# A change to a kernel

A Trainium2 kernel in raw Bass. Each change is traced through the code before it is run; then its result is given, and at the end why.

## The inputs

From the reference program:

~~~python
D_MODEL = 2048
BATCH = 1
SEQ = 512
DEPTH = 1
DEC_BATCH = 8
DEC_SEQ = 4
PAST_LEN = 4096
PAGE_SIZE = 128
D_MIX = D_MODEL
D_GLA = D_MIX // 2
GLA_HEADS = 4
GLA_DK = D_GLA // 2 // GLA_HEADS
GLA_DV = D_GLA // GLA_HEADS
GLA_RANK = 16
GLA_TAU = 16.0
GLA_CHUNK = 64
D_CONV = D_MIX // 4
CONV_W = 3
D_CM = D_MIX // 4
CM_HEADS = 4
CM_HD = D_CM // CM_HEADS
CM_CHUNK = 128
D_FF = ((8 * D_MODEL + 3 * 256 - 1) // (3 * 256)) * 256
EPS = 1e-6
IN_SIZES = (GLA_HEADS * GLA_DK, GLA_HEADS * GLA_DK, D_GLA, D_GLA, GLA_RANK,
            D_CONV, D_CONV, D_CONV, D_CM, D_CM)
D_IN = sum(IN_SIZES)
kernel_name = "hybrid_gla_shortconv_chunkmlp_step"
_drawn_inputs = setup_inputs
def setup_inputs(seed: int = 0) -> dict:
    key = jax.random.key(seed)
    ks = jax.random.split(key, 24)
    nrm = lambda k, s: jax.random.normal(k, s, dtype=jnp.float32)
    return {
        "x_prompt": nrm(ks[0], (BATCH, SEQ, D_MODEL)),
        "x_sample": nrm(ks[1], (DEC_BATCH, DEC_SEQ, D_MODEL)),
        "state_gla": nrm(ks[2], (DEPTH, DEC_BATCH, GLA_HEADS, GLA_DK, GLA_DV)),
        "state_conv": nrm(ks[3], (DEPTH, DEC_BATCH, CONV_W - 1, D_CONV)),
        "norm1_g": 1.0 + 0.05 * nrm(ks[4], (DEPTH, D_MODEL)),
        "w_in": nrm(ks[5], (DEPTH, D_MODEL, D_IN)) * D_MODEL ** -0.5,
        "w_a2": nrm(ks[6], (DEPTH, GLA_RANK, GLA_HEADS * GLA_DK)) * GLA_RANK ** -0.5,
        "b_a": 0.1 * nrm(ks[7], (DEPTH, GLA_HEADS * GLA_DK)),
        "gla_g": 1.0 + 0.05 * nrm(ks[8], (DEPTH, D_GLA)),
        "conv_w": nrm(ks[9], (DEPTH, CONV_W, D_CONV)) * CONV_W ** -0.5,
        "conv_b": 0.01 * nrm(ks[10], (DEPTH, D_CONV)),
        "cm_ln_g": 1.0 + 0.05 * nrm(ks[11], (DEPTH, D_CM)),
        "cm_ln_b": 0.01 * nrm(ks[12], (DEPTH, D_CM)),
        "cm_ws": 0.1 * nrm(ks[13], (DEPTH, CM_HEADS, CM_CHUNK, CM_CHUNK)),
        "cm_bs": 1.0 + 0.1 * nrm(ks[14], (DEPTH, CM_HEADS, CM_CHUNK)),
        "w_out": nrm(ks[15], (DEPTH, D_MIX, D_MODEL)) * D_MIX ** -0.5,
        "norm2_g": 1.0 + 0.05 * nrm(ks[16], (DEPTH, D_MODEL)),
        "w_gate": nrm(ks[17], (DEPTH, D_MODEL, D_FF)) * D_MODEL ** -0.5,
        "w_up": nrm(ks[18], (DEPTH, D_MODEL, D_FF)) * D_MODEL ** -0.5,
        "w_down": nrm(ks[19], (DEPTH, D_FF, D_MODEL)) * D_FF ** -0.5,
        "final_g": 1.0 + 0.05 * nrm(ks[20], (D_MODEL,)),
    }
def setup_inputs(seed=0):
    import zlib
    import numpy as np
    out = dict(_drawn_inputs(seed))
    spreads = {}
    factors = {'gla_g': 3.239, 'conv_b': 8.0, 'cm_ln_b': 5.759, 'cm_bs': 3.194, 'norm2_g': 2.826}
    for name, (base, spread) in spreads.items():
        noise = np.random.default_rng([zlib.crc32(name.encode()), seed]).standard_normal(out[name].shape)
        drawn = base * np.exp(spread * noise) if base else spread * noise
        out[name] = __import__('jax').numpy.asarray(drawn.astype(out[name].dtype))
    for name, factor in factors.items():
        out[name] = (out[name] * factor).astype(out[name].dtype)
    return out
~~~

## The kernel

This version passes the check below. Parts that the changes do not touch are left out, as marked.

~~~python
from contextlib import ExitStack
import concourse.bass as bass
from concourse import mybir
F32 = mybir.dt.float32
F32R = mybir.dt.float32r
I32 = mybir.dt.int32
ALU = mybir.AluOpType
ACT = mybir.ActivationFunctionType
P = 128
D = 2048
KT = D // P
TP = 512
DB, DS = 8, 4
TS = DB * DS
T = TP + TS
QB = P + DS
TH = T // 2
HEADS, DK, DV, RANK = 4, 128, 256, 16
# ... lines 19 to 22 left out
FT = DFF // P
EPS = 1e-6
T_Q, T_CV, T_CONV, T_CU, T_R, N_IN = 1, 17, 21, 33, 37, 45
HK = KT // 2
# ... lines 27 to 31 left out
NP = 7
NQ = 6
HQ = 6
Q_ORDER = (0, 1, 2, 3, 4, None, 5, 6)
NPQ = len(Q_ORDER)
# ... lines 37 to 40 left out
HP = HK // 2
PAIRS_H = (3, 3, 4, 4, 4, 4)
PAIR_AT = tuple(sum(PAIRS_H[:c]) for c in range(len(PAIRS_H)))
NCH = len(PAIRS_H)
BATCHES = KT // 4
C_B = C_OUT + NP * BATCHES
C_ST = C_B + KT
NS = FT + NCH * BATCHES
HID_FORM = (0, 3, 6, 1, 4, 2, 5)
TAIL = NS - BATCHES
C11, C22, C12, C21 = range(4)
PARTS = ((0, 1), (1, 1), (0, 0), (1, 0))
LAST_ORDER = (0, 1, 2, 5, 4, 3, 6)
# ... lines 54 to 56 left out
GROUPS = ((0, 2), (2, 4), (4, 6))
VAR1_AT = 8
VT_AT = tuple(C_T + i for i in range(3))
Z_AT = (C_T + 3, C_T + 6)
B_AT = tuple(C_T + 8 + 2 * i for i in range(5))
KDT_AT = C_T + 18
QS_AT = tuple(C_T + 20 + i for i in range(8))
MU_AT, VAR_CM_AT, VVT_AT, ZC_AT = C_T + 19, C_T + 21, C_T + 28, (C_T + 30, C_T + 32)
S_AT = (C_T + 25, C_T + 29, C_T + 32) + tuple(C_T + 33 + 2 * i for i in range(7))
# ... lines 66 to 75 stand in the diff
V_KINDS = A_KINDS + ("kdt", "zc", "qs")
def mixer_plan():
    plan = {}
    for kind, places in (("var1", (VAR1_AT,)), ("z", Z_AT), ("b", B_AT), ("kdt", (KDT_AT,)), ("qs", QS_AT),
                         ("mu", (MU_AT,)), ("var_cm", (VAR_CM_AT,)), ("vvt", (VVT_AT,)), ("zc", ZC_AT), ("vt", VT_AT),
                         ("p", P_AT), ("s", S_AT), ("on", ON_AT)):
        for i, c in enumerate(places):
            plan.setdefault(c, []).append((kind, i))
    order = [piece for c in sorted(plan) for piece in plan[c]]
    return plan, order
# ... lines 86 to 93 left out
def build(nc, xT, w_alr, w_in, w_kv, w_kc, w_oa, w_out, w_gu, w_d4, w_d3, vecs, wa2, wm, wsbd, bs, s0, cbuf, ident, tri, maskA, maskS,
          bmask, yT, gla_p, gla_s, conv_o, cmv):
    with ExitStack() as ctx:
        def sb(name, shape, dt=F32):
            return ctx.enter_context(nc.sbuf_tensor(name, shape, dt))
        def sem(name):
            return ctx.enter_context(nc.semaphore(name))
        vec = sb("vec", [P, NV])
        idn = sb("idn", [P, P])
        onesf = sb("onesf", [P, P])
        rstd = sb("rstd", [P, T])
        tmp = sb("tmp", [P, 2, T])
# ... lines 106 to 110 left out
        with nc.sbuf_tensor("y_first", [P, 4, HK, TH], F32) as y_first:
# ... lines 112 to 118 left out
        trunk = sb("trunk", [P, KT, T])
        with nc.sbuf_tensor("y_second", [P, 4, HK, TH], F32) as y_second:
# ... lines 121 to 149 left out
        S = sb("S", [P, HEADS, DV])
# ... lines 151 to 167 left out
        trf = trunk[:].rearrange("p k t -> p (k t)")
# ... lines 169 to 179 left out
        bsb = S[:].rearrange("p h e -> p (h e)")[:, 512:1024]
        kdf = kd[:].rearrange("p j d -> p (j d)")
        alr = alr_b[0:2 * RANK + 1, :]
        wa2s = kdf[0:2 * RANK + 1, T:T + HEADS * DK]
# ... lines 184 to 191 stand in the diff
        g23 = ctx.enter_context(nc.psum_tensor("g23", [P, 2, 512], F32))
        g = [g01[:, 0, :], g01[:, 1, :], g23[:, 0, :], g23[:, 1, :]]
        w_11, w_21 = w_raw[:, 0, :], w_raw[:, 1, :]
        pa, pb, pc, pd = acc[1], acc[0], g01, g23
# ... lines 196 to 198 left out
        hid = tmp[:].rearrange("p a t -> p (a t)").rearrange("p (b t) -> p b t", b=4)
# ... lines 200 to 204 left out
        sq4 = [b.rearrange("p (q t) -> p q t", q=2) for b in (tmp[:, 0, :], tmp[:, 1, :], gate, up)]
        form_hi = (sg_hi[:, 0], opf_hi[:, 0], opf_hi[:, 1], sg_hi[:, 1], opf_hi[:, 2], sg_hi[:, 2], opf_hi[:, 3])
        form_lo = (sg_lo[:, 0], opf_lo[:, 0], opf_lo[:, 1], sg_lo[:, 1], opf_lo[:, 2], sg_lo[:, 2], opf_lo[:, 3])
        mg = mxf[:, HK * T:].rearrange("p (i b t) -> p i b t", i=HP, b=4)
        ta_hi, ta_lo = ([o[:, f // 2, HP * (f % 2):HP * (f % 2) + HP] for f in range(4)] for o in (opf_hi, opf_lo))
# ... lines 210 to 212 left out
        y_out = [[y[:, f, 0:HP, :] for f in range(4)] for y in (y_first, y_second)]
# ... lines 214 to 236 left out
        chunk_done = sem("chunk_done")
# ... lines 238 to 288 left out
        var_done = sem("var_done")
# ... lines 290 to 305 left out
        seeded_d = sem("seeded_d")
        c_read = sem("c_read")
# ... lines 308 to 314 left out
        hf_out = sem("hf_out")
        form_in = [sem(f"form_in{i}") for i in range(NP)]
        y_done = sem("y_done")
        y_scaled = sem("y_scaled")
# ... lines 319 to 328 stand in the diff
        plan, order = mixer_plan()
        def number(piece):
            return order.index(piece) + 1
        def parts(kinds, piece):
            return sum(p[0] in kinds for p in order[:number(piece)])
# ... lines 334 to 350 left out
        def done(n):
            return C_ST + n + 1
# ... lines 353 to 382 left out
        def _(sp):
# ... lines 384 to 388 left out
            def load_x(i):
                sp.dma_start(trunk[:, 2 * i:2 * i + 2, :], xT[:, 2 * i:2 * i + 2, :]).then_inc(x_in[i], 16)
            sp.dma_start(vec[:], vecs).then_inc(consts_in, 16)
# ... lines 392 to 420 left out
            def load_s0(i, again=0):
# ... lines 422 to 425 left out
                else:
                    sp.wait_ge(chunk_done, C_T)
                sp.dma_start(S0[:, i % 2, :], s0_dram(s0, i)).then_inc(s0_in[i % 2], 16)
            def load_kv_block(s, j):
                if s == 0:
# ... lines 431 to 433 left out
                    else:
                        sp.wait_ge(chunk_done, 4)
# ... lines 436 to 458 left out
            for c in range(C_T, C_OUT):
                if c == C_T + 6:
                    sp.wait_ge(chunk_done, C_T)
# ... lines 462 to 476 left out
                if c == P_AT[-1] + 10:
                    sp.wait_ge(post_v, parts(V_KINDS, ("p", PAIRS - 1)))
                    sp.dma_start(gla_p.rearrange("h d e -> d h e"), S[:]).then_inc(stored, 16)
                    for i in range(4):
                        sp.dma_start(trunk[:, 4 * i:4 * i + 4, :], xT[:, 4 * i:4 * i + 4, :]).then_inc(x_back, 16)
# ... lines 482 to 495 left out
            def load_block(s, j):
# ... lines 497 to 502 left out
                if s == 0:
                    if j < 2:
                        sp.wait_ge(hi_ready, C_ST - 3 + j)
                        sp.wait_ge(lo_ready, C_ST - 3 + j)
# ... lines 507 to 530 left out
            def load_h(b):
                sp.dma_start(trunk[:, 4 * b:4 * b + 4, :], h_dram[:, 4 * b:4 * b + 4, :]).then_inc(h_in[b], 16)
# ... lines 533 to 566 left out
            for p, j in enumerate((0, 2, None, None, None, None, None)):
                sp.wait_ge(chunk_done, done(last + p))
# ... lines 569 to 571 left out
            for s in range(FT + 1, NS):
# ... lines 573 to 583 left out
                        load_form(1, p)
                if c == 1 and b == 0:
                    load_form(1, 5)
                    load_form(1, 6)
                if b and 0 < c < NCH - 1:
# ... lines 589 to 595 stand in the diff
                    sp.dma_start(yT[:, a, k:k + 2, :], y_out[a][k // HP][:, k % HP:k % HP + 2, :])\
                        .then_inc(stored, 16)
            sp.wait_ge(stored, 16 * (1 + 1 + KT))
            sp.wait_ge(cmv_out, 16)
# ... lines 600 to 602 left out
        def _(pool):
            nc.gpsimd.memset(one[:], 0.0).then_inc(zeroed, 1)
            pool.wait_ge(zeroed, 1)
            nc.gpsimd.memset(onesf[:], 1.0).then_inc(zeroed, 1)
# ... lines 607 to 615 left out
            w3 = wmm.rearrange("p (h t) -> p h t", h=4)
            nc.gpsimd.affine_select(out=w3, in_=w3, compare_op=ALU.is_ge, fill=0.0, base=0,
                                    pattern=[[0, 4], [1, P]], channel_multiplier=-1).then_inc(zeroed, 1)
            pool.wait_ge(zeroed, 6)
# ... lines 620 to 627 stand in the diff
                                            ALU.mult).then_inc(out_p, 1)
        @block.scalar
        def _(act):
            own, took = Count(), Count()
            def chain(ins):
                ins.then_inc(a_own, 1)
                act.wait_ge(a_own, own.up())
            def load_tables(function):
                chain(nc.scalar.activation(one[:], one[:], function))
            def take():
                act.wait_ge(v_to_a, took.up())
            def split_hi(c, slot):
                act.wait_ge(w_landed[slot % RAW], landed(c, slot))
                if not isinstance(c, int) or c >= 6:
                    act.wait_ge(chunk_done, c - 3)
                nc.scalar.copy(w_hi[:, slot % RING, :], w_raw[:, slot % RAW, :]).then_inc(hi_ready, 1)
            act.wait_ge(zeroed, 1)
            load_tables(ACT.Sqrt)
# ... lines 646 to 649 left out
            for k in range(KT):
                act.wait_ge(x_in[k // 2], 16)
                nc.scalar.mul(op_hi[:, k, :], trunk[:, k, :], vec[:, V_G1 + k:V_G1 + k + 1]).then_inc(op_h, 1)
# ... lines 653 to 660 left out
            def t_hi_kv(i):
                at, end = GROUPS[i]
                act.wait_ge(kvt_made, 3 * (i + 1))
                nc.scalar.copy(th[:, :, at:end, :], xg[:, at:end, :, :].rearrange("p i b t -> p b i t")).then_inc(kvt_h, 1)
            act.wait_ge(alr_w, 1)
            for k in range(KT):
                if k >= 2:
                    act.wait_ge(sq_add, k - 1)
                nc.scalar.activation(tmp[:, k % 2, :], trunk[:, k, :], ACT.Square).then_inc(sq_done, 1)
                if k < 2 * HQ:
                    act.wait_ge(op_rdy, k + 1)
                    nc.scalar.mul(trunk[:, k, :], trunk[:, k, :], vec[:, V_G1 + k:V_G1 + k + 1]).then_inc(x_scaled, 1)
                if k == HK:
                    split_hi(6, 6)
                    act.wait_ge(chunk_done, 4)
# ... lines 676 to 679 left out
                if k == 13:
                    act.wait_ge(chunk_done, 6)
# ... lines 682 to 692 left out
            def gate_tile(i, function):
                take()
                nc.scalar.activation(tmp[:, i % 2, :], tmp[:, i % 2, :], function).then_inc(silu_r, 1)
# ... lines 696 to 698 left out
            def post(kind, i):
# ... lines 700 to 706 left out
                elif kind == "z":
                    js = range(4) if i == 0 else (4,)
# ... lines 709 to 719 left out
                elif kind == "b":
                    w = 4 * (P if i < 4 else TS)
                    nc.scalar.activation(ex_p[:, 0:w], g[0][:, 0:w], ACT.Exp).then_inc(a_to_v, 1)
                    nc.scalar.activation(ex_n[:, 0:w], g[0][:, 0:w], ACT.Exp, scale=-1.0).then_inc(a_to_v, 1)
# ... lines 724 to 808 left out
            def seed_d_kv(s):
                side = slice(s % 2, s % 2 + 1)
                bank_read_kv(s, C21)
                nc.scalar.copy(pd[:, side, 0:TH], pb[:, side, 0:TH]).then_inc(seeded_d_kv, 1)
            def kv_block_hi(s, pos):
                n, side, idx = NPQ * s + pos, slice(s % 2, s % 2 + 1), Q_ORDER[pos]
# ... lines 815 to 933 left out
            def block_hi(s, idx, copied=False):
# ... lines 935 to 937 left out
                which = product_at(s, idx)
                if which in (0, 3):
                    act.wait_ge(blk_in[which], 16 * (s + 1))
                elif which == 6:
                    wait_22(act, s)
                else:
                    act.wait_ge(s_made, 4 * s + (0, 1, 2, 0, 3, 4, 0)[which])
                src = block_of(s, which)
                w = columns(s)
                nc.scalar.copy(w_hi[:, (C_ST + n) % RING, 0:w], src[:, 0:w]).then_inc(hi_ready, 1)
# ... lines 948 to 959 left out
            def finish(m):
                act.wait_ge(y_done, m // 4 + 1)
                if m < 2:
                    act.wait_ge(hsq_add, KT + 2)
                square(trunk[:, m, :], KT + m)
                if m < KT - 8:
                    finish_gain(m)
            def finish_gain(m):
                nc.scalar.mul(trunk[:, m, :], trunk[:, m, :], vec[:, V_GF + m:V_GF + m + 1]).then_inc(y_scaled, 1)
            def part_of(i):
                return rows(BATCHES - 1)[:, :, PARTS[i][0], PARTS[i][1], :]
            def part_square(i):
                act.wait_ge(y_part, i + 1)
                if i < 2:
                    act.wait_ge(hsq_add, 2 * KT - 3 + i)
                nc.scalar.activation(sq4[i], part_of(i), ACT.Square).then_inc(part_sq, 1)
            def part_gain(i):
                act.wait_ge(part_sq, i + 1)
                for q in range(2):
                    m = KT - 4 + 2 * q + PARTS[i][0]
                    nc.scalar.mul(part_of(i)[:, q, :], part_of(i)[:, q, :], vec[:, V_GF + m:V_GF + m + 1])\
                        .then_inc(y_scaled, 1)
# ... lines 982 to 993 left out
            act.wait_ge(chunk_done, done_a(NP * BATCHES - 3))
            act.wait_ge(ca_read, 4 * (BATCHES - 1))
            seed_da(BATCHES - 1)
            for c in range(C_B + 1, C_B + 4):
                act.wait_ge(chunk_done, c - 3)
                split_hi(c, c)
            for c in range(C_B, C_ST):
                act.wait_ge(chunk_done, c + 1)
# ... lines 1002 to 1034 left out
            def std():
                act.wait_ge(var_done, 1)
                for a, t in enumerate((pc, pd)):
                    last = nc.scalar.activation(rstd[:, a * TH:(a + 1) * TH], t[:, 1, 0:TH], ACT.Sqrt, bias=EPS,
                                                scale=1.0 / D)
                last.then_inc(std_done, 1)
            for s in range(1, NS - 1):
                for idx in range(NP):
# ... lines 1043 to 1052 left out
                        if idx == 5 and s % 2 == 0:
                            hidden_single_hi(s - 1)
                    if s == FT + 1 and idx == 0:
                        hidden_t_hi(s - 2)
                    if s == FT + 2 * BATCHES and idx == NP - 1:
# ... lines 1058 to 1100 stand in the diff
                w_h = w_hi[:, slot % RING, j * P:(j + 1) * P]
                w_l = w_lo[:, slot % RING, j * P:(j + 1) * P]
                for n, (w, x) in enumerate(((w_h, rhs_hi), (w_h, rhs_lo), (w_l, rhs_hi))):
                    for a in range(2):
# ... lines 1105 to 1107 left out
            def chunk(c, slot, t, par, ks, start, stop, rhs_hi=op_hi, rhs_lo=op_lo, ready=None):
# ... lines 1109 to 1112 left out
                for j, k in enumerate(ks):
                    if ready is not None:
                        ready(k)
                    last = products(par, slot, j, k, start and j == 0, stop and j == len(ks) - 1, rhs_hi, rhs_lo)
                last.then_inc(chunk_done, 1)
            pe.wait_ge(zeroed, 2)
            for _ in range(WARM):
                nc.tensor.matmul(g01[:, 0, 0:P], onesf[:], onesf[:], start=True, stop=True)
            pe.wait_ge(alr_w, 1)
            def alr_products(k):
                pe.wait_ge(op_rdy, k + 1)
                for n, x in enumerate((op_hi, op_lo)):
                    for a in range(2):
                        mm = nc.tensor.matmul(g23[:, a, 0:TH], alw[:, k, :], x[:, k, a * TH:(a + 1) * TH],
                                              start=(k == 0 and n == 0), stop=(k == KT - 1 and n == 1))
                        if k == KT - 1 and n == 1:
                            mm.then_inc(chunk_done, 1)
# ... lines 1130 to 1133 left out
            for k in range(KT):
# ... lines 1135 to 1140 left out
                if k % HK == HK - 1:
                    mm.then_inc(chunk_done, 1)
# ... lines 1143 to 1160 left out
            def piece(kind, i):
# ... lines 1162 to 1249 left out
                elif kind == "qs":
                    h, half = i // 2, i % 2
# ... lines 1252 to 1258 left out
                elif kind == "s":
# ... lines 1260 to 1269 left out
                    if i >= 2:
                        n = i - 2
                        h, half = n // 2, n % 2
# ... lines 1273 to 1280 left out
            def tile_half(c):
                t, half = tile_of(c), c % 2
# ... lines 1283 to 1285 left out
            def kv_product(s, pos):
                n, side, idx = NPQ * s + pos, s % 2, Q_ORDER[pos]
# ... lines 1288 to 1290 left out
                if idx is None:
                    for bank, m, a in ((pa, 0, 0), (pc, 0, 1), (pb, 1, 1), (pd, 1, 0)):
# ... lines 1293 to 1296 left out
                        for j in range(KT - 2 * HQ):
                            at, k = (m * (KT - 2 * HQ) + j) * P, 2 * HQ + j
# ... lines 1299 to 1333 left out
            def mix_product(s, idx):
# ... lines 1335 to 1338 left out
                for q in range(2):
                    out = banks[idx][:, q, 0:TH]
                    for j in range(HP):
                        at = (q * HP + j) * P
# ... lines 1343 to 1347 left out
                last.then_inc(chunk_done, 1)
            pe.wait_ge(fa_rdy, 1)
            for s in range(BATCHES):
                for idx in range(NP):
# ... lines 1352 to 1357 left out
                    elif idx == 0:
                        pe.wait_ge(ca_read, 4 * (s - 1) + C11 + 1)
                    elif idx == 1 and s:
                        pe.wait_ge(ca_read, 4 * (s - 1) + C12 + 1)
# ... lines 1362 to 1373 left out
            with pe.Fori(0, KT // 4) as i:
                for s in range(4):
                    pe.wait_ge(ca_read, 4 * (BATCHES - 1) + (C11, C22)[s % 2] + 1)
                    chunk(i * 4 + (C_B + s), C_B + s, i * 4 + (N_IN + s), N_IN + s, range(HK, KT), True, True)
            def product(c, n, sides, h, e=0, ready=None, which=None, ends=True):
                slot, idx = (C_ST + n) % RING, n % NP if which is None else which
                pe.wait_ge(hi_ready, c - 1)
                fresh = idx < 2
                for q in sides:
                    out = banks[idx][:, q, 0:TH]
                    if idx in BACKWARD:
                        out = out[:, ::-1]
                    at = q * h if n >= NP * FT else 0
                    for j in range(h):
                        if ready is not None:
                            ready(j)
                        w_h = w_hi[:, slot, (at + j) * P:(at + j + 1) * P]
                        x_h, x_l = form_hi[idx][:, e + j, :], form_lo[idx][:, e + j, :]
                        if idx in BACKWARD:
                            x_h, x_l = x_h[:, ::-1], x_l[:, ::-1]
                        for i, x in enumerate((x_h, x_l)):
                            nc.tensor.matmul(out, w_h, x, start=fresh and j == 0 and i == 0, stop=False,
                                             skip_group_check=True)
                    if q == sides[0]:
                        pe.wait_ge(lo_ready, c - 1)
                    for j in range(h):
                        w_l, x_h = w_lo[:, slot, (at + j) * P:(at + j + 1) * P], form_hi[idx][:, e + j, :]
                        if idx in BACKWARD:
                            x_h = x_h[:, ::-1]
                        last = nc.tensor.matmul(out, w_l, x_h, start=False, stop=j == h - 1, skip_group_check=True)
                if ends:
                    last.then_inc(chunk_done, 1)
            def quad(c, n, s, first=False, second=False):
                side = (n // NP) % 2
                for idx in range(NP):
                    ready = None
                    if idx == 0:
                        pe.wait_ge(c_read, s * 4 + C11 + 1)
# ... lines 1412 to 1417 left out
                    elif idx == 1 and not first:
                        pe.wait_ge(c_read, s * 4 + C12 + 1)
# ... lines 1420 to 1425 left out
                    elif idx == 6:
                        pe.wait_ge(seeded_d, s + 1)
# ... lines 1428 to 1441 left out
                    if first and idx == 0:
                        pe.wait_ge(hi_ready, C_ST - 1)
# ... lines 1444 to 1447 left out
                    if first and idx == NP - 1:
# ... lines 1449 to 1452 left out
                        last.then_inc(var_done, 1)
            for q in range(4):
                quad(C_ST + NP * q, NP * q, q, first=q == 0, second=q == 1)
            with pe.Fori(1, FT // 4) as i:
                for q in range(4):
                    quad(i * (4 * NP) + (C_ST + NP * q), NP * q, i * 4 + q)
            for s in range(FT, NS - 1):
                ch, b = divmod(s - FT, BATCHES)
                for idx in range(NP):
                    if idx == 0:
                        pe.wait_ge(c_read, 4 * s + C11 + 5)
                    elif idx == 1:
                        pe.wait_ge(c_read, 4 * s + C12 + 5)
# ... lines 1466 to 1469 left out
                    elif idx == 5:
                        pe.wait_ge(p5_out, s + 1)
                    elif idx == 6:
                        pe.wait_ge(seeded_d, s + 1)
# ... lines 1474 to 1495 stand in the diff
                if pos == 0:
                    pe.wait_ge(c_read, 4 * (NS - 1) + C11 + 5)
                elif pos == 1:
                    pe.wait_ge(c_read, 4 * (NS - 1) + C12 + 5)
                elif pos == 2:
                    pe.wait_ge(seeded, NS)
                elif pos == 3:
                    pe.wait_ge(p5_out, NS)
# ... lines 1504 to 1527 stand in the diff
            def chain(ins):
                ins.then_inc(v_own, 1)
                dve.wait_ge(v_own, own.up())
            def take():
# ... lines 1532 to 1538 left out
            def op_lo_scaled(k, n, gcol):
                dve.wait_ge(op_h, n)
                nc.vector.scalar_tensor_tensor(out=op_lo[:, k, :], in0=trunk[:, k, :], scalar=vec[:, gcol:gcol + 1],
                                               in1=f32(op_hi[:, k, :]), op0=ALU.mult, op1=ALU.subtract)\
# ... lines 1543 to 1557 left out
            def t_made_kv(i):
                at, end = GROUPS[i]
# ... lines 1560 to 1567 left out
            def t_lo_kv(i):
                at, end = GROUPS[i]
                dve.wait_ge(kvt_h, i + 1)
                nc.vector.tensor_tensor(tl[:, :, at:end, :], xg[:, at:end, :, :].rearrange("p i b t -> p b i t"),
                                        f32(th[:, :, at:end, :]), ALU.subtract).then_inc(kvt_rdy, 1)
            for k in range(KT):
                dve.wait_ge(sq_done, k + 1)
                if k == 0:
                    nc.vector.tensor_copy(rstd[:], tmp[:, 0, :]).then_inc(sq_add, 1)
                else:
                    dve.wait_ge(sq_add, k)
                    nc.vector.tensor_tensor(rstd[:], rstd[:], tmp[:, k % 2, :], ALU.add).then_inc(sq_add, 1)
# ... lines 1580 to 1630 left out
            def mask_kd(n):
                h, half = n // 2, n % 2
# ... lines 1633 to 1639 left out
            def post(kind, i):
# ... lines 1641 to 1657 left out
                elif kind == "b":
# ... lines 1659 to 1671 left out
                    ends = ex_p[:, 0:4 * w].rearrange("p (h n l) -> p h n l", h=HEADS, n=n)[:, :, :, lc - 1]
# ... lines 1673 to 1759 left out
                elif kind == "s":
# ... lines 1761 to 1772 left out
                    else:
                        n = i - 2
                        h, half = n // 2, n % 2
# ... lines 1776 to 1942 left out
            def mix_outputs(s, piece):
                y = rows(s)
                dve.wait_ge(chunk_done, done_a(NP * s + (3, 4, 5, 6)[piece]))
                if piece == C11:
                    out, bank = y[:, :, 0, 0, :], pa
                elif piece == C22:
                    dve.wait_ge(seeded_da, s + 1)
                    out, bank = y[:, :, 1, 1, :], pb
                elif piece == C12:
                    out, bank = y[:, :, 0, 1, :], pc
                else:
                    out, bank = y[:, :, 1, 0, :], pd
# ... lines 1955 to 2046 left out
            def add_square(n):
                before = n + 1 if n < KT else n + 2
                dve.wait_ge(hsq_done, n + 1)
                dve.wait_ge(hsq_add, before)
                nc.vector.tensor_tensor(rstd[:], rstd[:], tmp[:, n % 2, :], ALU.add).then_inc(hsq_add, 1)
# ... lines 2052 to 2081 left out
            def block_lo(s, idx):
                n = NP * s + idx
                src = block_of(s, product_at(s, idx))
                w, slot = columns(s), (C_ST + n) % RING
                dve.wait_ge(hi_ready, split(n))
                nc.vector.tensor_tensor(w_lo[:, slot, 0:w], src[:, 0:w], f32(w_hi[:, slot, 0:w]), ALU.subtract)\
                    .then_inc(lo_ready, 1)
            def sum_block(s, i):
                w = columns(s)
                if i == 0:
                    dve.wait_ge(blk_in[1], 16 * (s + 1))
                    wait_22(dve, s)
                    if s:
                        dve.wait_ge(lo_ready, split(NP * s - 2))
                    out, x, y, op = w_s, w_21, home_22(s), ALU.add
                elif i == 1:
                    dve.wait_ge(lo_ready, split(NP * s + 1))
                    out, x, y, op = w_s, w_s, w_11, ALU.subtract
                elif i == 2 and s > FT:
                    dve.wait_ge(hid_done, FT)
                    dve.wait_ge(lo_ready, split(NP * (s - 1) + 4))
                    out, x, y, op = w_t, w_11, w_21, ALU.subtract
                elif i == 2:
                    out, x, y, op = w_11, w_11, w_21, ALU.subtract
                else:
                    dve.wait_ge(blk_in[3], 16 * (s + 1))
                    dve.wait_ge(lo_ready, split(NP * s + 2))
                    out, x, y, op = w_s, w_12, w_s, ALU.subtract
                nc.vector.tensor_tensor(out[:, 0:w], x[:, 0:w], y[:, 0:w], op).then_inc(s_made, 1)
            def summands(s):
                y = rows((s - FT) % BATCHES)
                dve.wait_ge(c_read, 8 + 4 * s + (C21 + 1 if s < TAIL else C22 + 1 if s < NS - 1 else 0))
                dve.wait_ge(u2_out, s + 1)
                dve.wait_ge(p5_out, s + 1)
                nc.vector.tensor_tensor(y[:, :, :, 1, :], y[:, :, :, 1, :], up_sb, ALU.add).then_inc(summed, 1)
                dve.wait_ge(summed, s - FT + 1)
            def outputs(s, piece):
# ... lines 2119 to 2162 left out
                else:
                    nc.vector.tensor_tensor(y[:, :, 1, 0, :], y[:, :, 1, 0, :], pd[:, :, 0:TH], ALU.add)\
                        .then_inc(c_read, 1)
                    if TAIL <= s < NS - 1:
                        dve.wait_ge(c_read, 8 + 4 * s + C21 + 1)
                        dve.nop().then_inc(y_done, 1)
                if s == NS - 1:
                    dve.wait_ge(c_read, 8 + 4 * s + (C12, C22, C11, C21).index(piece) + 1)
                    dve.nop().then_inc(y_part, 1)
            def hidden(q):
                dve.wait_ge(gate_act, q + 1)
                dve.wait_ge(c_read, 8 + 4 * q + C21 + 1)
                nc.vector.tensor_tensor(hid[:, 2 * (q % 2):2 * (q % 2) + 2, :], two(gate),
                                        two(up), ALU.mult).then_inc(hid_done, 1)
# ... lines 2177 to 2185 left out
            nc.vector.memset(rstd[:], 0.0).then_inc(hsq_add, 1)
# ... lines 2187 to 2228 left out
            for c in range(C_B, C_ST):
                dve.wait_ge(chunk_done, c + 1)
                m = c - C_B
                residual(m)
                if m == KT - 2:
                    dve.wait_ge(acc_free, N_IN + KT - 1)
                    dve.nop().then_inc(c_read, 1)
# ... lines 2236 to 2264 left out
            dve.nop().then_inc(c_read, 7)
# ... lines 2266 to 2274 left out
            add_square(KT - 3)
            block_lo(0, 5)
            block_lo(0, 6)
            form_t_lo(3, 0, HK, 9)
            add_square(KT - 2)
            add_square(KT - 1)
            block_lo(1, 0)
            sum_block(1, 0)
            block_lo(1, 1)
            sum_block(1, 1)
            sum_block(1, 2)
            block_lo(1, 2)
            block_lo(1, 3)
            sum_block(1, 3)
            block_lo(1, 4)
            block_lo(1, 5)
            outputs(0, C11)
            block_lo(1, 6)
            outputs(0, C22)
# ... lines 2294 to 2300 stand in the diff
                    if idx == 1:
# ... lines 2302 to 2310 stand in the diff
                            hidden_t_lo(s - 2)
                        outputs(s - 1, C22)
                        sum_block(s, 0)
                        if s > TAIL:
                            summands(s - 1)
                    if idx == 1:
                        sum_block(s, 1)
# ... lines 2318 to 2324 stand in the diff
                    if idx == 5 and s <= FT and s % 2 == 0:
                        hidden_forms(s - 1)
                    if s > TAIL and idx >= 4:
                        add_square(KT + 4 * (s - 1 - TAIL) + idx - 4)
                    if s > TAIL + 1 and idx == 0:
                        add_square(KT + 4 * (s - 1 - TAIL) - 1)
                    if s == FT + 2 and idx == NP - 1:
                        nc.vector.memset(rstd[:], 0.0).then_inc(hsq_add, 1)
            def add_part(i):
                half = rstd[:, PARTS[i][1] * TH:(PARTS[i][1] + 1) * TH]
# ... lines 2335 to 2373 stand in the diff
        ("conv_o", (P, 4, 2 + 2 * DB)), ("cmv", (P, 4, TS)))
def kernel(**inputs):
    import numpy as np
    import concourse.bacc as bacc
# ... lines 2378 to 2384 left out
    x = np.concatenate([a["x_prompt"].reshape(TP, D), a["x_sample"].reshape(TS, D)])
    w = a["w_in"][0]
    parts, at = [], 0
    for n in (HEADS * DK, HEADS * DK, HEADS * DV, HEADS * DV, RANK, 512, 512, 512, 512, 512):
        parts.append(w[:, at:at + n])
        at += n
# ... lines 2391 to 2454 left out
~~~

## The check

Each version is built for the chip and then run in the instruction-level simulator with its race detector on. The run must end, and the outputs must be finite and agree with the reference within bounds. A version can fail by a data race, a semaphore race, a deadlock, NaN or inf, wrong values, a read of memory that it has not written, or a refusal by the build. The simulator fills memory that was never written with NaN and refuses most reads of bytes that still belong to an earlier tile. The race detector takes semaphore waits and drains, with what follows from them, as order. Queue order serves between TensorE's matmuls and transposes, except in the row-tile case below; on another engine it does not order a compute instruction's write after an earlier compute instruction's read, whatever the distance. It also counts as data races, when nothing orders them, two engines on one PSUM bank and 32-partition quadrant, reads included; two matmuls from different row tiles of one tiling mode into one bank and quadrant; and two Pool instructions in which different Q7 cores both read or both write the same 16 partitions, the cores being counted from each operand's start partition. A wait on an engine's compute instruction covers its earlier compute instructions. Most reads of SBUF or PSUM bytes last written under another tensor's name are refused, padding included.

## Change 1, to the kernel above

~~~diff
--- before.py
+++ after.py
@@ -66,10 +66,8 @@
 P_AT = tuple(C_T + 34 + 2 * i for i in range(4))
 OSQ_AT = C_T + 40
 ON_AT = tuple(C_T + 42 + 2 * i for i in range(4))
-BLOCKS = tuple((a * TH + at, skip, w) for a in range(2)
-               for at, skip, w in ((0, 0, P), (P, 0, P), (TH - P, 3 * P - TH, TH - 2 * P)))
 WARM = 18
-NV_OUT = 12
+NV_OUT = 10
 SPLIT_AT = {1: 2, 3: 3, 10: 4, 15: 5}
 V_G1, V_G2, V_GF, V_GLA, V_CW, V_CB, V_LG, V_LB, NV = 0, 16, 32, 48, 56, 68, 72, 76, 80
 A_KINDS = ("var1", "vt", "z", "b", "mu", "var_cm", "vvt", "p", "s", "on")
@@ -184,8 +182,6 @@
         q_first = zp[:, 2:2 + T]
         osq = kdf[:, 0:2 * T].rearrange("p (a t) -> p a t", a=2)
         orstd = kdf[:, 2 * T:3 * T]
-        colf = vec[:, V_G1:V_G1 + len(BLOCKS)]
-        diag = tmp[:].rearrange("p a t -> p (a t)")[:, 0:len(BLOCKS) * P]
         al_raw = tmp[:].rearrange("p a t -> p (a t)")[:, 0:KT * RANK]
         acc = [ctx.enter_context(nc.psum_tensor(f"acc{i}", [P, 2, 512], F32)) for i in range(2)]
         g01 = ctx.enter_context(nc.psum_tensor("g01", [P, 2, 512], F32))
@@ -319,10 +315,8 @@
         y_part = sem("y_part")
         part_sq = sem("part_sq")
         part_add = sem("part_add")
-        std_col = sem("std_col")
-        diagonals = sem("diagonals")
-        factor_psum = sem("factor_psum")
-        factor_copy = sem("factor_copy")
+        std_row = sem("std_row")
+        factor = sem("factor")
         out_v = sem("out_v")
         out_p = sem("out_p")
         stored = sem("stored")
@@ -589,7 +583,7 @@
                     for p in ((0, 1, 2), (3, 4), (5, 6))[b - 1]:
                         sp.wait_ge(chunk_done, done(NP * (FT + BATCHES * c) - NP + p))
                         load_form(c + 1, p)
-            for a, order in ((1, (0, 2, 12, 4, 14, 6, 8, 10)), (0, (0, 2, 4, 12, 6, 14, 8, 10))):
+            for a, order in ((1, (0, 10, 2, 12, 4, 6, 14, 8)), (0, (0, 10, 2, 4, 12, 6, 8, 14))):
                 for k in order:
                     made, n = (out_v, k // 2 + 1) if k < NV_OUT else (out_p, (k - NV_OUT) // 2 + 1)
                     sp.wait_ge(made, n + (1 - a) * (NV_OUT if k < NV_OUT else KT - NV_OUT) // 2)
@@ -620,8 +614,8 @@
             nc.gpsimd.affine_select(out=wsb[:], in_=wsb[:], compare_op=ALU.is_ge, fill=0.0, base=0,
                                     pattern=[[0, 4], [1, TS]], channel_multiplier=-1).then_inc(zeroed, 1)
             for i, a in enumerate((1, 0)):
-                pool.wait_ge(factor_copy, i + 1)
-                pool.wait_ge(y_scaled, 12 + 8 * i)
+                pool.wait_ge(factor, i + 1)
+                pool.wait_ge(y_scaled, KT + 4 * i)
                 for k in range(NV_OUT, KT, 2):
                     y = trunk[:, k:k + 2, a * TH:(a + 1) * TH]
                     nc.gpsimd.tensor_tensor(y_out[a][k // HP][:, k % HP:k % HP + 2, :], y, rstd[:, a * TH:(a + 1) * TH].unsqueeze(1).to_broadcast([P, 2, TH]),
@@ -1058,43 +1052,38 @@
                         load_tables(ACT.Sqrt)
                     if s > TAIL and idx >= 3:
                         finish(4 * (s - 1 - TAIL) + idx - 3)
-            def column_std(a, bank, n):
+            def row_std(a, sums, n):
                 act.wait_ge(var_done, n)
-                nc.scalar.activation(colf[:, 3 * a:3 * a + 3], bank[:, a, 0:3], ACT.Sqrt, bias=EPS, scale=1.0 / D)\
-                    .then_inc(std_col, 1)
-            def copy_factor(a, bank, n):
-                act.wait_ge(factor_psum, n)
-                nc.scalar.copy(rstd[:, a * TH:(a + 1) * TH], bank[:, 1, 0:TH]).then_inc(factor_copy, 1)
+                nc.scalar.activation(rstd[:, a * TH:(a + 1) * TH], sums, ACT.Sqrt, bias=EPS, scale=1.0 / D)\
+                    .then_inc(std_row, 1)
             for idx in range(3):
                 block_hi(NS - 1, idx)
             bank_copy(NS - 1, 4)
+            finish(KT - 8)
+            finish(KT - 7)
+            finish_gain(KT - 8)
             block_hi(NS - 1, 3)
             bank_copy(NS - 1, 5)
             block_hi(NS - 1, 4, copied=True)
-            finish(KT - 8)
             bank_copy(NS - 1, 6)
             block_hi(NS - 1, 5, copied=True)
-            finish(KT - 7)
+            finish(KT - 6)
             block_hi(NS - 1, 6, copied=True)
-            finish(KT - 6)
             finish(KT - 5)
+            for m in range(KT - 7, KT - 4):
+                finish_gain(m)
             part_square(0)
-            act.wait_ge(c_read, 4 * NS + 4 + 2)
+            act.wait_ge(chunk_done, done(NP * (NS - 1) + 4))
             seed_d(NS - 1)
             part_square(1)
             part_gain(0)
             part_gain(1)
-            column_std(1, pc, 2)
+            row_std(1, pc[:, 1, 0:TH], 2)
             part_square(2)
-            for m in range(KT - 8, KT - 5):
-                finish_gain(m)
-            copy_factor(1, pb, 2)
-            finish_gain(KT - 5)
             part_square(3)
             part_gain(2)
+            row_std(0, pa[:, 0, 0:TH], 3)
             part_gain(3)
-            column_std(0, pa, 3)
-            copy_factor(0, pc, 4)
         @block.tensor
         def _(pe):
             def products(t, slot, j, k, start, stop, rhs_hi, rhs_lo):
@@ -1474,22 +1463,12 @@
                     if b == 0:
                         pe.wait_ge(form_in[idx], 32 * (ch + 1))
                     product(C_ST + NP * s + idx, NP * s + idx, (0, 1), PAIRS_H[ch], 4 * (ch % 2))
-            def column_sums(a, bank, bufs):
-                for n, buf in enumerate(bufs):
-                    if a == 0 and n == 1:
-                        pe.wait_ge(part_sq, 4)
-                    for j in range(3):
-                        at = BLOCKS[j][0]
-                        last = nc.tensor.matmul(bank[:, a, j:j + 1], buf[:, at:at + P], onesf[:, 0:1],
-                                                start=n == 0 and j == 0, stop=n == len(bufs) - 1, skip_group_check=True)
-                last.then_inc(var_done, 1)
-            def factor(a, bank, side):
-                for j in range(3):
-                    at, skip, w = BLOCKS[j]
-                    last = nc.tensor.matmul(bank[:, side, at + skip:at + skip + w], onesf[:],
-                                            diag[:, (3 * a + j) * P + skip:(3 * a + j) * P + skip + w],
-                                            start=True, stop=True, skip_group_check=True)
-                last.then_inc(factor_psum, 1)
+            def square_sums(out, bufs, start=True, stop=True):
+                for i, buf in enumerate(bufs):
+                    last = nc.tensor.matmul(out, onesf[:], buf, start=start and i == 0,
+                                            stop=stop and i == len(bufs) - 1, skip_group_check=True)
+                if stop:
+                    last.then_inc(var_done, 1)
             n, read = NP * (NS - 1), 4 * NS + 4
             h, e = PAIRS_H[NCH - 1], 4 * ((NCH - 1) % 2)
             for pos in range(NP):
@@ -1504,24 +1483,16 @@
                 elif pos == 4:
                     pe.wait_ge(u2_out, NS)
                 elif pos == 6:
-                    pe.wait_ge(seeded_d, NS)
-                    product(C_ST + n + pos, n + pos, (0,), h, e, which=LAST_ORDER[pos], ends=False)
                     pe.wait_ge(c_read, read + 1)
                     pe.wait_ge(part_add, 1)
-                    column_sums(1, pc, (rstd[:, TH:T],))
-                    product(C_ST + n + pos, n + pos, (1,), h, e, which=LAST_ORDER[pos])
-                    pe.wait_ge(c_read, read + 2)
-                    pe.wait_ge(diagonals, 1)
-                    factor(1, pb, 0)
-                    factor(1, pb, 1)
-                if pos < NP - 1:
-                    product(C_ST + n + pos, n + pos, (0, 1), h, e, which=LAST_ORDER[pos])
+                    square_sums(pc[:, 1, 0:TH], (rstd[:, TH:T],))
+                    pe.wait_ge(seeded_d, NS)
+                product(C_ST + n + pos, n + pos, (0, 1), h, e, which=LAST_ORDER[pos])
             pe.wait_ge(c_read, read + 3)
-            pe.wait_ge(part_add, 2)
-            column_sums(0, pa, (rstd[:, 0:TH], sq4[3][:, 0, :], sq4[3][:, 1, :]))
-            pe.wait_ge(diagonals, 2)
-            factor(0, pc, 0)
-            factor(0, pc, 1)
+            pe.wait_ge(part_sq, 3)
+            square_sums(pa[:, 0, 0:TH], (rstd[:, 0:TH], sq4[2][:, 0, :], sq4[2][:, 1, :]), stop=False)
+            pe.wait_ge(part_sq, 4)
+            square_sums(pa[:, 0, 0:TH], (sq4[3][:, 0, :], sq4[3][:, 1, :]), start=False)
         @block.vector
         def _(dve):
             own, took = Count(), Count()
@@ -2294,7 +2265,7 @@
             outputs(0, C12)
             outputs(0, C21)
             hidden(0)
-            for s in range(2, NS):
+            for s in range(2, NS - 1):
                 for idx in range(NP):
                     if idx == 0:
                         outputs(s - 1, C11)
@@ -2302,9 +2273,6 @@
                         outputs(s - 1, C12)
                     if idx == 2:
                         outputs(s - 1, C21)
-                    if s == NS - 1 and idx == NP - 1:
-                        summands(s)
-                        outputs(s, C12)
                     block_lo(s, idx)
                     if idx == 0:
                         if s >= 3 and s % 2 and s <= FT + 1:
@@ -2318,7 +2286,7 @@
                         sum_block(s, 2)
                     if idx == 2 and FT < s <= TAIL:
                         summands(s - 1)
-                    if idx == (2 if s == NS - 1 else 3):
+                    if idx == 3:
                         sum_block(s, 3)
                     if idx == 4 and s <= FT:
                         hidden(s - 1)
@@ -2335,39 +2303,55 @@
                 dve.wait_ge(part_sq, i + 1)
                 for q in range(2):
                     chain(nc.vector.tensor_tensor(half, half, sq4[i][:, q, :], ALU.add))
-            outputs(NS - 1, C22)
-            add_square(2 * KT - 5)
+            def row_factor(a, n):
+                half = rstd[:, a * TH:(a + 1) * TH]
+                dve.wait_ge(std_row, n)
+                nc.vector.reciprocal(half, half).then_inc(factor, 1)
+            def scale(a, ks):
+                dve.wait_ge(factor, 2 - a)
+                dve.wait_ge(y_scaled, KT - 4)
+                for k in ks:
+                    y = trunk[:, k:k + 2, a * TH:(a + 1) * TH]
+                    nc.vector.tensor_tensor(y_out[a][k // HP][:, k % HP:k % HP + 2, :], y,
+                                            rstd[:, a * TH:(a + 1) * TH].unsqueeze(1).to_broadcast([P, 2, TH]),
+                                            ALU.mult).then_inc(out_v, 1)
+            last = NS - 1
+            outputs(last - 1, C11)
+            block_lo(last, 0)
+            outputs(last - 1, C22)
+            sum_block(last, 0)
+            summands(last - 1)
+            add_square(KT + 7)
+            outputs(last - 1, C12)
+            block_lo(last, 1)
+            sum_block(last, 1)
+            sum_block(last, 2)
+            outputs(last - 1, C21)
+            block_lo(last, 2)
+            sum_block(last, 3)
+            add_square(KT + 8)
+            block_lo(last, 3)
+            add_square(KT + 9)
+            block_lo(last, 4)
+            summands(last)
+            block_lo(last, 5)
+            add_square(KT + 10)
+            outputs(last, C12)
+            add_square(KT + 11)
+            outputs(last, C22)
             dve.wait_ge(hsq_add, 2 * KT - 2)
             add_part(0)
             add_part(1)
             dve.nop().then_inc(part_add, 1)
-            outputs(NS - 1, C11)
-            def diagonal(a, n):
-                js = slice(3 * a, 3 * a + 3)
-                dve.wait_ge(std_col, n)
-                chain(nc.vector.reciprocal(colf[:, js], colf[:, js]))
-                nc.vector.tensor_tensor(diag.rearrange("p (j t) -> p j t", j=len(BLOCKS))[:, js, :],
-                                        idn[:].unsqueeze(1).to_broadcast([P, 3, P]),
-                                        colf[:, js].unsqueeze(2).to_broadcast([P, 3, P]), ALU.mult)\
-                    .then_inc(diagonals, 1)
-            def scale(a, bank, ks):
-                for k in ks:
-                    y = trunk[:, k:k + 2, a * TH:(a + 1) * TH]
-                    nc.vector.tensor_tensor(y_out[a][k // HP][:, k % HP:k % HP + 2, :], y,
-                                            bank[:, 0, 0:TH].unsqueeze(1).to_broadcast([P, 2, TH]), ALU.mult)\
-                        .then_inc(out_v, 1)
-            diagonal(1, 1)
-            add_part(2)
-            dve.nop().then_inc(part_add, 1)
-            outputs(NS - 1, C21)
-            dve.wait_ge(factor_psum, 1)
-            dve.wait_ge(y_scaled, 8)
-            scale(1, pb, range(0, 4, 2))
-            dve.wait_ge(y_scaled, 16)
-            scale(1, pb, range(4, NV_OUT, 2))
-            diagonal(0, 2)
-            dve.wait_ge(factor_psum, 3)
-            scale(0, pc, range(0, NV_OUT, 2))
+            block_lo(last, 6)
+            row_factor(1, 1)
+            outputs(last, C11)
+            scale(1, (0,))
+            outputs(last, C21)
+            scale(1, (2, 4, 6))
+            row_factor(0, 2)
+            scale(1, (8,))
+            scale(0, range(0, NV_OUT, 2))
 INS = ("xT", "w_alr", "w_in", "w_kv", "w_kc", "w_oa", "w_out", "w_gu", "w_d4", "w_d3", "vecs", "wa2", "wm", "wsbd", "bs", "s0", "cbuf",
        "ident", "tri", "maskA", "maskS", "bmask")
 OUTS = (("yT", (P, 2, KT, TH)), ("gla_p", (HEADS, DK, DV)), ("gla_s", (HEADS, 2, P, 4 * DV)),
~~~

### Trace

1. Hunks in order.
 - Constants: `BLOCKS` gone, `NV_OUT` 12 to 10, so DVE scales k=0..8 and Pool k=10,12,14.
 - Setup: `colf`, `diag` gone.
 - Semaphores: four removed, `std_row`, `factor` added.
 - SP: store order of `yT`.
 - Pool: waits on `factor` and `y_scaled`, reads `rstd`.
 - ACT: `row_std` writes `rstd` from PSUM; finishes and gains reordered; `seed_d(NS-1)` now waits on `chunk_done`.
 - PE: `square_sums` into `pc[:,1]` and `pa[:,0]`; product pos 6 no longer split.
 - DVE: last trip unrolled; `row_factor`, `scale` added; `add_part(2)` gone.

2. SP order. For a=1: `(0, 10, 2, 12, 4, 6, 14, 8)`. k<10 uses `out_v` n=k//2+1, that is 1..5; k≥10 uses `out_p` (k-10)//2+1, that is 1..3. For a=0 the added amount is 10//2=5 and (16-10)//2=3. DVE issues a=1 as 0, 2,4,6, 8, then a=0 0..8: ten increments in the order counted. Pool issues three for a=1, then three for a=0. The order agrees. Sixteen stores match `KT` in the final wait.

3. `y_scaled` counts. `finish(m)` calls `finish_gain` for m<KT-8=8, giving 8. The tail gives gains of m=8, then 9,10,11: 12 = KT-4. `part_gain(i)` adds 2 each: gains 0,1 give 16, gains 2,3 give 20. Pool waits `KT + 4*i` = 16, 20. Parts 0 and 1 have `PARTS` (0,1),(1,1), the a=1 half, m=12,14 and 13,15. So 16 covers a=1 of all k, and 20 covers a=0. DVE waits 12 and reads trunk k≤8, so m≤9. Gains in ACT order: m=8 is the 9th, 9..11 reach 12. Closed by the value 12 covering every m below 12.

4. Can the finishes be reached? `finish(m)` waits `y_done >= m//4+1`: m=8..11 needs 3. `y_done` rises in `outputs(s, C21)` for TAIL ≤ s < NS-1, TAIL=NS-4, so s=NS-4, NS-3, NS-2; the third comes from `outputs(last-1, C21)`. ACT calls `finish(8)` after `block_hi(last, 0..2)` and `bank_copy(last, 4)`. Before, `finish(KT-8)` came after `block_hi(last, 4)`. DVE reaches `outputs(last-1, C21)` after `block_lo(last,1)`, `sum_block` 1 and 2, which need hi 0, 1 and blocks from SP.
`outputs(last-1, C21)` needs PE's product of trip last-1 and maybe a seed, issued earlier. DVE's `summands(last-1)` needs u2_out, p5_out of last-1, made by `bank_copy(NS-2, …)` in the previous ACT trip or the left-out lines; in the old loop `summands(s-1)` sat at idx 0 of s=NS-1 too, so the place is kept. `bank_copy(last, 4)` waits on a PE product of the last trip; which position is in lines left out. `LAST_ORDER` is (0,1,2,5,4,3,6), and `bank_copy(.,4)` was already ahead of `block_hi(last,3)`, so product pos 2 or earlier presumably; that call and its predecessors did not move. It needs DVE to reach `block_lo(last, 2)` at most.

5. Square chain. `finish(m)` calls `square(trunk m, KT+m)`, whose body is left out. `add_square(n)` waits `hsq_done >= n+1` and reads `tmp[:, n%2]`. Numbers: `add_square(KT+7)` is m=7, +8..+11 for m=8..11. In the old loop at s=last (s>TAIL+1), idx 0 gave `KT+4*(2)...`: s-1-TAIL = NS-2-(NS-4)=2, so idx 0 gave KT+7, idx 4,5,6 gave KT+8,9,10; then `2*KT-5`=KT+11. The same set. ACT `finish(3)`-style trips: s=NS-2 gives s-1-TAIL=1, m=4..7. So m=7 is squared before the tail. Good.
The square of m=9 writes `tmp[:,1]`, last read by `add_square(KT+7)`; m=10 writes `tmp[:,0]`, needing `add_square(KT+8)`. ACT's `square` presumably waits `hsq_add`. Does ACT block? `finish(8)` needs `add_square(KT+6)`, `finish(9)` needs KT+7: both ahead on DVE of, or not behind, anything awaiting ACT block 3. DVE before KT+7: outputs C11, C22, block_lo 0, sum_block 0, summands; fine. `outputs(last-1, C21)`, needed by `finish(8)`, precedes `block_lo(last,2)`, which needs only hi 2. `sum_block(last,3)` and `add_square(KT+8)` need finish(8). Then `block_lo(last,3)` needs hi 3, after finish(9). `add_square(KT+9)` needs finish(9), done. `block_lo(last,4)` needs hi 4. Then `summands(last)` needs c_read for C22 only where `s < NS-1`, else +0: 8+4*last = 4*NS+4, all outputs of last-1; plus u2_out, p5_out of NS from the bank copies 5/6.

6. Bank copy 6 and `block_lo`. ACT: `block_hi(3)`, `bank_copy(5)`, `block_hi(4)`, `bank_copy(6)`, `block_hi(5)`, `finish(10)`, `block_hi(6)`, `finish(11)`. `bank_copy(last,5)` and `(…,6)` depend on products whose lo splits DVE must have made. Arguments 4, 5, 6 have `copied=True` in `block_hi` on ACT, with one `bank_copy` each before `block_hi` 3/4/5. The body is left out. `p5_out`, `u2_out` appear to come from it. If `bank_copy(.,6)` yields `u2_out` of NS: PE pos 4 waits `u2_out, NS` and pos 3 waits `p5_out, NS`. The bank must be read after an earlier product. `summands(last)` on DVE precedes `block_lo(last,5)`; formerly it sat after block_lo 5. ACT's `block_hi(5)` follows all three copies, so all copies must be satisfiable with DVE at most at `block_lo(4)`. PE pos 3 waits p5_out; which products feed u2_out(NS) cannot be later than pos 3, since pos 4 waits for it. A wait ahead of pos 3 on p5_out likewise rests on pos 2 or earlier. So both need lo 0..3 only, and DVE has issued these. Closes at `pe.wait_ge(u2_out, NS)` at pos 4.

7. `finish(10)` before `block_hi(6)`: needs `add_square(KT+8)`; DVE has it. `finish(11)` needs KT+9; had. `add_square(KT+10)` follows `block_lo(5)`, `add_square(KT+11)` follows `outputs(last, C12)`.
`outputs(last, C12)` reads pc, needs a product; `(C12, C22, C11, C21).index` gives the order C12, C22, C11, C21, and the calls keep it. C12 in the old code stood before `block_lo(last,6)` as well. C22 used to stand after `block_lo(last, 6)`; now it stands before. The question: does C22 need product pos 6 or seed_d? `seed_d(NS-1)` copies into pd from a bank. Earlier ACT waited `c_read, 4*NS+4+2` before `seed_d`: that is after C12 and C22 outputs. So C22 must precede seed_d and pos 6 formerly; the old PE pos 6 waited `seeded_d, NS`, so C22 could not depend on pos 6. Hence C22 does not need `block_lo(6)`. No cycle there.

8. `seed_d` now waits `chunk_done, done(NP*(NS-1)+4)`, the product at pos 4, rather than C22's read. For the KV twin, `seed_d_kv` copies pb to pd. Here it probably reads pb on ACT while DVE's C22 reads pb: two engines on one PSUM bank, a conflict counted "reads included". Does something order them? ACT path before `seed_d`: `part_square(0)` waits `y_part >= 1` (C12) and `hsq_add >= 2*KT-3` = 29.
`hsq_add` counts: memset 1, each add 1, a second memset at FT+2. `add_square(n)` for n≥KT waits n+2, so add_square(n) raises it to n+3. Value 29 follows add_square(26)=KT+10, which precedes `outputs(last, C12)`. So nothing on DVE after C12 is implied. C22 follows add_square(KT+11), and `seed_d` may run before, during or after C22. Old wait explicit on `c_read` +2.

9. Which bank does C22 read? In `mix_outputs`, C22 reads pb, after `seeded_da` at `dve.wait_ge(seeded_da, s + 1)`: the DVE read waits for ACT's seed. In the mixer, then, the read order is seed first, C22 afterwards. The `outputs` lines 2119 to 2162 are left out, and may carry the analogous wait `seeded_d, s+1` for C22.
With it, the order would be DVE after ACT here: seed, then C22. But with the old wait `c_read, 4*NS+4+2` in ACT before `seed_d`, that would be a deadlock: C22 waiting seed, seed waiting C22. `outputs` thus would have to skip that wait at s == NS-1. A change to `outputs` would be visible in the diff and none is. Base of c_read: DVE does C12 as 8+4*s+1 = 4*NS+5 = `4*NS+4+1`; C22 gives +2. So the old order was C22 then seed, and `outputs` at the last s cannot wait for the seed unconditionally.

10. Test for another order. `seed_d` body is left out; if it carries a `bank_read(s, C21)` like `bank_read_kv(s, C21)`, that waits on pd having been read for an earlier C21, and perhaps on the product. For the KV one `bank_read_kv(s, C21)` guards pd's former contents, not pb. `outputs` contains the `chunk_done` wait for C22's product. Whether C22 at the last s might wait for `seeded_d` under other words is not printed; step 9's deadlock argument excludes it in the old code for s=NS-1. So the old explicit wait was the only printed ordering of ACT's pb read against DVE's pb read, and it is gone. The PSUM page states two engines reading one bank and quadrant at once collide, ScalarE with VectorE included. The time: seed_d needs part_square(0) on ACT, which follows y_part 1 (after C12); DVE meanwhile goes to add_square(KT+11), then C22. These are about level in time.

11. PE tail. pos 6: waits `c_read, read+1` (C12 read pc), `part_add 1`, then sums into `pc[:,1,0:TH]`, then product into both sides of pd. part_add follows C22 and `add_part(0,1)`; `part_square(1)` needs y_part 2 = C22, after seed_d on ACT. No cycle. `block_lo(6)` follows part_add and needs hi 6: fine. `row_std(1, …, 2)` waits var_done 2: first var_done from the mid quad gives 1, then 2, then 3. `row_std` writes `rstd[:,TH:T]`, after PE read it. Then `row_factor(1,1)` on DVE after std_row 1. `outputs(last, C11)` follows `row_factor`, and reads pa.

12. `square_sums(pa[:,0,...])` waits `c_read read+3` (C11), `part_sq 3`. It reads `rstd[:,0:TH]`, last written by add_squares, covered by part_add. `sq4[2]`, `sq4[3]` are gate, up; `part_square(2)` needs y_part 3 (C11); square 3 needs C21. Operands are read as F32 as earlier. var_done fires on the stopping call: 3. `onesf` still whole. `row_std(0)` before `part_gain(3)`; `scale(0)` waits factor 2, and Pool 20. In-place reciprocal on rstd by DVE: ordered by `std_row`.

13. WAR on `y_out`, read by PE? DVE `scale(1,(0,))` after C11 writes a part of `y_second`, over form buffers; whether product pos 6 could still read rows there is the question. `y_out[a][k//HP]` spans f 0..1-plus with HP=4, k=0 at f=0. pos 6 uses `form_hi[6]`, an opf slice 3. Formerly scale(1, pb, …) waited `factor_psum 1`, which came after pos 6 completed. Now `scale(1,(0,))` and Pool's k=10 need only factor 1, which follows the pc sums, ahead of pos 6. Pool k=10 uses f=2, and k=12,14 f=3. With parts of the buffer allocations left out, whether f=3 aliases form 6 cannot be told from the print. A second possible race.

14. Forecast: a race is the only serious candidate. The first met is ACT's `seed_d` against DVE's C22 on one bank, with the removed `c_read` wait; after it Pool's `y_out` writes during product 6. It is tempered by seed_d, `outputs` and the aliasing being unprinted: if seed_d reads pb, the pair is unordered. Were the seed a read of another bank, the version would likely pass, since counts and the order of waits close. The deadlock search found no cycle.

Verdict before the run: it fails with a data race (chance of passing: 42 in 100).

### Result

The version failed with a data race.

~~~text
PsumBankConflict: PSUM bank conflict (core 0): Activation READ(acc0) and the earlier DVE READ(acc0) both use PSUM bank 0, partitions 0-31, and nothing orders them: the earlier instruction is DVE instruction #1962 and engine Activation is only synchronized with DVE instructions through #1960.
Prior Instruction I-20926 : DVE TensorTensor wait:S[chunk_done]>=632 out=[dt.float32@trunk_set+7344:[[8704, 128], [1088, 2], [1, 272]]] in=[dt.float32@trunk_set+7344:[[8704, 128], [1088, 2], [1, 272]], dt.float32@acc0_set:[[1024, 128], [512, 2], [1, 272]]] op=AluOpType.add  update:S[c_read]++1
Current Instruction I-4527 : ACT TensorCopy wait:S[c_read]>=276 out=[dt.float32@g23_set:[[1024, 128], [512, 2], [1, 272]]] in=[dt.float32@acc0_set:[[1024, 128], [512, 2], [1, 272]]]  update:S[seeded_d]++1
~~~

## Trying a fix

Step 10 found this fault: ACT's `seed_d` copy of acc0, which is `pb`, stops at `c_read>=276`, that is `4 * NS + 4`. DVE's C22 add, #1962, raises the count to 278. The removed wait for 278 has to stand again before the seed.

~~~diff
--- before.py
+++ after.py
@@ -1074,5 +1074,5 @@
                 finish_gain(m)
             part_square(0)
-            act.wait_ge(chunk_done, done(NP * (NS - 1) + 4))
+            act.wait_ge(c_read, 4 * NS + 4 + 2)
             seed_d(NS - 1)
             part_square(1)
~~~

Count 278 follows the C22 read, which itself waits for `chunk_done>=632`, so the product stays covered. DVE needs only `finish(11)` before C22, and ACT has issued it, so no cycle appears. The early `y_out` writes use rows 0 to 3 of each form, while the last product reads rows 4 to 7. Unprinted `square` and the aliases remain the risk of a second fault. Chance of passing: 80 in 100.

The patched version passed the check.

The pass confirms that the wait for 278 closes the conflict without a deadlock; the patched version was not run on a chip. It cures the fault and gives up one part of the change, a seed that may overlap the C22 read. The forecast's "DVE needs only" is too narrow, since C22 also waits for the product. Its rows 0 to 3 and 4 to 7 recount, but their aliasing is a guess at left-out lines.

## Why change 1 failed

The check's statement gives the rule: two engines on one PSUM bank and quadrant, reads included, need an order. Before the change, `act.wait_ge(c_read, 4 * NS + 4 + 2)` gave it; a `chunk_done` wait orders ACT after PE's product and after what PE had waited for, and C22's read comes only after that product. On a chip, where the reads overlap, the Trainium skill's PSUM page measures ScalarE against VectorE reads raising `PSUM_COLLISION` and returning wrong data.

The trace in hindsight. The forecast was right. Steps 8 to 10 decided it: `hsq_add` 29 recounts to `add_square(26)`, which stands ahead of C12, and `y_part` 1 to C12, so neither reaches C22. One reason in step 5 is false, without effect on the verdict: by its printed waits `sum_block(last, 3)` needs `blk_in[3]` and `lo_ready`, not `finish(8)`; of the two calls named there only `add_square(KT + 8)` needs it. Steps 9 and 10 rested on the left-out bodies of `outputs` and `seed_d`, and excluded a hidden seed wait by the deadlock that it would have caused in the old code; the message confirms that `seed_d` reads `pb`. Steps 4 to 6 also leaned on the unprinted `bank_copy` and `square`; the patched version ends, so no deadlock sits there. Step 13's doubt met no report in the patched version, which leaves those lines as they were. The printed indices speak against it too: `y_out` takes rows 0 to 3 of each form, while product 6, with `e` = 4 and `h` = 4, reads rows 4 to 7, though where the buffers alias is not printed.

To carry over. When a wait in front of a PSUM read is swapped for one on the bank's producer, check which other engine also reads that bank, and recount whether any remaining wait reaches past that read.
